# A change to a kernel

A Trainium2 kernel in Tile for eight cores. Each change is traced through the code before it is run; then its result is given, and at the end why.

## The inputs

From the reference program:

~~~python
D_MODEL = 2048
BATCH = 1
SEQ = 256
DEPTH = 1
MIX_WIDTH = D_MODEL
CHUNK = 128
SGU_HEADS = 8
SGU_WIDTH = MIX_WIDTH // 2
SGU_HEAD_DIM = SGU_WIDTH // SGU_HEADS
RET_HEADS = 8
RET_WIDTH = MIX_WIDTH - SGU_WIDTH
RET_HEAD_DIM = RET_WIDTH // RET_HEADS
IN_WIDTH = 2 * SGU_WIDTH + 4 * RET_WIDTH
D_FF = ((8 * D_MODEL // 3 + 255) // 256) * 256
ROPE_BASE = 10000.0
EPS = 1e-6
kernel_name = "hybrid_sgu_retention_block"
_first_inputs = setup_float32
_narrow_inputs = setup_float32
_drawn_inputs = setup_float32
def setup_float32(seed: int = 0) -> dict:
    key = jax.random.key(0)
    ks = jax.random.split(key, 18)
    f = jnp.float32
    n = lambda k, shape, s: jax.random.normal(k, shape, f) * s
    return {
        "x": jax.random.normal(ks[0], (BATCH, SEQ, D_MODEL), f),
        "norm1_g": 1.0 + n(ks[1], (DEPTH, D_MODEL), 0.02),
        "w_in": n(ks[2], (DEPTH, D_MODEL, IN_WIDTH), D_MODEL ** -0.5),
        "sgu_ln_g": 1.0 + n(ks[3], (DEPTH, SGU_HEADS, SGU_HEAD_DIM), 0.02),
        "sgu_ln_b": n(ks[4], (DEPTH, SGU_HEADS, SGU_HEAD_DIM), 0.02),
        "w_spatial": n(ks[5], (DEPTH, SGU_HEADS, CHUNK, CHUNK), CHUNK ** -0.5),
        "b_spatial": 1.0 + n(ks[6], (DEPTH, SGU_HEADS, CHUNK), 0.02),
        "ret_gn_g": 1.0 + n(ks[7], (DEPTH, RET_HEADS, RET_HEAD_DIM), 0.02),
        "ret_gn_b": n(ks[8], (DEPTH, RET_HEADS, RET_HEAD_DIM), 0.02),
        "w_out": n(ks[9], (DEPTH, MIX_WIDTH, D_MODEL), MIX_WIDTH ** -0.5),
        "norm2_g": 1.0 + n(ks[10], (DEPTH, D_MODEL), 0.02),
        "w_gate": n(ks[11], (DEPTH, D_MODEL, D_FF), D_MODEL ** -0.5),
        "w_up": n(ks[12], (DEPTH, D_MODEL, D_FF), D_MODEL ** -0.5),
        "w_down": n(ks[13], (DEPTH, D_FF, D_MODEL), D_FF ** -0.5),
        "final_norm_g": 1.0 + n(ks[14], (D_MODEL,), 0.02),
    }
def setup_float32(seed=0):
    import zlib
    import numpy as np
    out = dict(_first_inputs(seed))
    spreads = {}
    factors = {'sgu_ln_g': 7.903,
     'sgu_ln_b': 7.821,
     'b_spatial': 5.05,
     'ret_gn_g': 8.0,
     'ret_gn_b': 8.0,
     'norm2_g': 5.061,
     'final_norm_g': 2.783}
    for name, (base, spread) in spreads.items():
        noise = np.random.default_rng([zlib.crc32(name.encode()), seed]).standard_normal(out[name].shape)
        drawn = base * np.exp(spread * noise) if base else spread * noise
        out[name] = __import__('jax').numpy.asarray(drawn.astype(out[name].dtype))
    for name, factor in factors.items():
        out[name] = (out[name] * factor).astype(out[name].dtype)
    return out
def setup_float32(seed=0):
    out = dict(_narrow_inputs(seed))
    wider = {'sgu_ln_g': 4.13,
     'sgu_ln_b': 4.11,
     'b_spatial': 3.97,
     'ret_gn_g': 4.27,
     'ret_gn_b': 4.52,
     'final_norm_g': 3.13}
    for name, times in wider.items():
        mean = out[name].mean()
        out[name] = (mean + times * (out[name] - mean)).astype(out[name].dtype)
    return out
def setup_float32(seed=0):
    import zlib
    import numpy as np
    out = dict(_drawn_inputs(seed))
    spreads = {}
    factors = {}
    for name, (base, spread) in spreads.items():
        noise = np.random.default_rng([zlib.crc32(name.encode()), seed]).standard_normal(out[name].shape)
        drawn = base * np.exp(spread * noise) if base else spread * noise
        out[name] = __import__('jax').numpy.asarray(drawn.astype(out[name].dtype))
    for name, factor in factors.items():
        out[name] = (out[name] * factor).astype(out[name].dtype)
    return out
def setup_inputs():
    return {k: jnp.asarray(v).astype(jnp.bfloat16) for k, v in setup_float32(0).items()}
~~~

## The kernel

This version passes the check below.

~~~python
from contextlib import ExitStack
import numpy as np
import ml_dtypes
from concourse import mybir
import concourse.bass as bass
from concourse.replica_groups import get_cc_xor_peer_info
bf = mybir.dt.bfloat16
f32 = mybir.dt.float32
AF = mybir.ActivationFunctionType
OP = mybir.AluOpType
ET = mybir.EngineType
AX = mybir.AxisListType
ALL = ("core_a", "core_b", "hbm")
HEAD = ("core_b", "hbm", "core_a")
P = 128
EPS = 1e-6
D = 2048
FF = 704
def input_shard_spec():
    return {
        "x": (None, None, "core_a"),
        "norm1_g": (None, "core_a"),
        "w_in": (None, "core_a", None),
        "sgu_ln_g": (None, HEAD, None),
        "sgu_ln_b": (None, HEAD, None),
        "w_spatial": (None, HEAD, None, None),
        "b_spatial": (None, HEAD, None),
        "ret_gn_g": (None, HEAD, None),
        "ret_gn_b": (None, HEAD, None),
        "w_out": (None, None, ALL),
        "norm2_g": (None, ALL),
        "w_gate": (None, None, ALL),
        "w_up": (None, None, ALL),
        "w_down": (None, ALL, None),
    }
def _tables():
    b16 = ml_dtypes.bfloat16
    half = 64
    inv = 1.0 / (10000.0 ** (np.arange(half, dtype=np.float32) / half))
    ang = np.arange(256, dtype=np.float32)[:, None] * inv[None, :]
    cos, sin = np.cos(ang), np.sin(ang)
    cosd = np.concatenate([cos, cos], 1)
    sind = np.concatenate([-sin, sin], 1)
    rot = np.stack([cosd, sind], 0).reshape(2, 2, 128, 128).transpose(2, 0, 1, 3).reshape(128, 512)
    heads = np.array([2 * (r % 4) + r // 4 for r in range(8)], dtype=np.float64)
    lg = np.log(1.0 - np.exp2(-5.0 - heads))
    j = np.arange(128)[:, None]
    i = np.arange(256)[None, :]
    dec = np.where(i >= j, np.exp((i - j)[None] * lg[:, None, None]), 0.0) * 128.0 ** -0.5
    tril_t = np.arange(128)[:, None] <= np.arange(128)[None, :]
    misc = np.concatenate([rot, tril_t], 1)
    return misc.astype(b16), dec.astype(b16), np.eye(128).astype(b16)
def kernel(tc, ins, outs):
    nc = tc.nc
    sy, ac, ve, pe, gp = nc.sync, nc.scalar, nc.vector, nc.tensor, nc.gpsimd
    misc_np, dec_np, eye_np = _tables()
    misc_d = nc.inline_tensor(misc_np, name="misc_tab")
    dec_d = nc.inline_tensor(dec_np, name="dec_tab")
    eye_d = nc.inline_tensor(eye_np, name="eye_tab")
    with ExitStack() as st:
        sb = st.enter_context(tc.sbuf_pool(name="sb", bufs=1))
        ps = st.enter_context(tc.tile_pool(name="ps", bufs=1, space=bass.MemoryType.PSUM))
        def T(name, shape, dt=bf):
            return sb.tile(shape, dt, name=name)
        def bank(name, b, shape, dt=f32):
            return ps.tile(shape, dt, name=name, tag=f"bank{b}", bufs=1)
        def T2(name, shape, dt=bf):
            return [T(f"{name}{t}", shape, dt) for t in range(2)]
        rec1 = T("rec1", [P, 516])
        rec2 = T2("rec2", [P, 256])
        rec3 = T2("rec3", [P, 256])
        yg = T2("yg", [P, 8, 256])
        xg = T2("xg", [P, 8, 256])
        xs = T2("xs", [P, 8, 2])
        x1own = T2("x1own", [P, 256])
        dn = T2("dn", [P, 4, 8, 64])
        fin = T2("fin", [P, 4, 8, 64])
        shared = [rec1, *rec2, *rec3, *yg, *xg, *xs, *x1own, *dn, *fin]
        nsem = 5 + 2 + 2 + 2 + 2 + 8 + 8
        ac.preload_act_table(AF.Silu)
        warm = T("warm", [P, 512])
        ve.memset(warm[:], 0.0)
        nhalf = T("nhalf", [P, 2], f32)
        ve.memset(nhalf[:], -0.5)
        eps = T("eps", [P, 1], f32)
        ve.memset(eps[:], EPS)
        ones = T("ones", [1, P])
        ve.memset(ones[:], 1.0)
        cc = st.enter_context(tc.collective(replica_groups=[list(range(8))], shared_outs=[s[:] for s in shared], sems=nsem))
        sem = iter(list(cc.sems))
        st.enter_context(tc.manual_schedule(engines={ET.PE, ET.Activation, ET.DVE, ET.SP, ET.Pool}))
        pid_v = ve.partition_id()
        aa = ve.snap(pid_v // 4)
        rows = T("rows", [8, P])
        eye = T("eye", [P, P])
        xt = T("xt", [P, 2, 1024])
        sy.dma_start(out=rows[:], in_=ins["norm1_g"].rearrange("o (k p) -> (o k) p", p=P))
        sy.dma_start(out=eye[:], in_=eye_d[:, :])
        for t in range(2):
            ac.dma_start(out=xt[:, t, :], in_=ins["x"][0, t * P:(t + 1) * P, :])
        pid = sy.partition_id()
        jj = sy.snap(pid % 4)
        win = sb.tile([P, 6, 8, 256], bf, name="win", tag="win")
        wsrc = ins["w_in"].rearrange("o (k p) (g c) -> (o p) k g c", p=P, g=6)
        Q, K, VR, VS, G, U = 2, 3, 4, 1, 5, 0
        held = {}
        def after(event, dma):
            held.setdefault(event, []).append(dma)
        def happened(event, ins_):
            for d in held.pop(event, ()):
                tc.add_manual_dep(d.ins, ins_.ins.name, mybir.DependencyInfo(
                    mybir.DependencyClass.Sync, mybir.DependencyReason.SCHED_ONLY), reason=event)
        def load(out, in_):
            return sy.dma_start(out=out, in_=in_)
        def load_win(g):
            return load(win[:, g], wsrc[:, :, g, bass.ds(jj * 256, 256)])
        misc = T("misc", [P, 640])
        rot = misc[:, 0:512].rearrange("p (s t d) -> p s t d", s=2, t=2)
        tril = misc[:, 512:640]
        dec = T("dec", [P, 256])
        ws_raw = T("ws_raw", [P, P])
        bc = {n: T(n, [P, P]) for n in ("sgu_ln_g", "sgu_ln_b", "ret_gn_g", "ret_gn_b")}
        bsp = T("bsp", [1, P])
        n2rows = T("n2rows", [2, P])
        wout = T("wout", [P, 16, 256])
        wo_src = ins["w_out"].rearrange("o (k p) c -> (o p) k c", p=P)
        xres = T("xres", [P, 2, 256])
        wgu = T("wgu", [P, 16, 2 * FF])
        wg_src = ins["w_gate"].rearrange("o (k p) c -> (o p) k c", p=P)
        wu_src = ins["w_up"].rearrange("o (k p) c -> (o p) k c", p=P)
        wd = T("wd", [P, 6, D])
        def load_bc(n):
            return load(bc[n][:], ins[n][0, 0:1, :].to_broadcast([P, P]))
        load_win(Q)
        load_win(K)
        load_win(VR)
        load(misc[:], misc_d[:, :])
        load_win(VS)
        load(ws_raw[:], ins["w_spatial"][0, 0])
        load(dec[:], dec_d[bass.ds(pid, 1), :, :].rearrange("o p i -> (o p) i"))
        after("k1", load_win(G))
        load_win(U)
        for n in ("sgu_ln_g", "ret_gn_g", "ret_gn_b", "sgu_ln_b"):
            i = load_bc(n)
            if n == "sgu_ln_g":
                after("vs0", i)
        load(bsp[:], ins["b_spatial"][0, 0:1, :])
        for q in range(4):
            i = load(wout[:, 4 * q:4 * q + 4], wo_src[:, 4 * q:4 * q + 4])
            if q == 2:
                after("u0", i)
        load(xres[:], ins["x"].rearrange("o (t p) c -> (o p) t c", p=P)[:, :, bass.ds(jj * 256, 256)])
        load(n2rows[:], ins["norm2_g"].rearrange("o (k p) -> (o k) p", p=P))
        wgu_gate = {0: "u1", 1: "sc1", 2: "y1", 4: "x1"}
        for k in range(0, 16, 2):
            for h, src in enumerate((wg_src, wu_src)):
                i = load(wgu[:, k:k + 2, h * FF:(h + 1) * FF], src[:, k:k + 2, :])
                if k + h in wgu_gate:
                    after(wgu_gate[k + h], i)
        for f in range(6):
            n = 128 if f < 5 else 64
            load(wd[0:n, f, :], ins["w_down"][0, f * P:f * P + n, :])
        def rsqrt(out, in_):
            gp.tensor_tensor(out=out, in0=in_, in1=nhalf[:, 0:out.shape[1]], op=OP.pow)
        nwarm = [0]
        def keep_warm(b, n, w=512):
            nwarm[0] += 1
            a = bank(f"warm{nwarm[0]}", b, [P, 512])
            for _ in range(n):
                pe.matmul(a[:, 0:w], lhsT=warm[:, 0:P], rhs=warm[:, 0:w], start=True, stop=True)
        def swap(dst, pay):
            s = next(sem)
            for arm in tc.SwitchCoreId([ET.Pool], n=128):
                r = arm.logical % 8
                info = get_cc_xor_peer_info(arm.logical, 4, node_id_4=arm.node_id_4)
                cc.remote_dma(dst[:], pay[:, 1 - r // 4], remote_sem=s, pid=info.peer_pid,
                              routing_id=info.peer_routing_id, dma_engine_mask=info.peer_dma_mask)
                cc.wait_inc(s, bin(info.peer_dma_mask).count("1"), acquire=[dst[:]])
        def spread(dst, src, **kw):
            s = next(sem)
            inc = cc.remote_dma_broadcast_einops(dst, src, remote_sem=s, **kw)
            cc.wait_inc(s, inc, acquire=[dst])
        def mine(pay, at=0, n=256):
            return pay[:, bass.ds(aa, 1), at:at + n].rearrange("p o c -> p (o c)")
        keep_warm(7, 6)
        g1 = T("g1", [P, 8])
        prow = bank("prow", 4, [P, 8], bf)
        pe.transpose(out=prow[:], in_=rows[:], identity=eye[0:8, 0:8])
        ve.tensor_copy(out=g1[:], in_=prow[:])
        ssq = T("ssq", [P, 2], f32)
        xT = T2("xT", [P, 8, P])
        junk = T("junk", [P, 1024])
        for t in range(2):
            for h in range(2):
                px = bank(f"px{t}{h}", 2 * t + h, [P, 4, P], bf)
                for k in range(4):
                    pe.transpose(out=px[:, k], in_=xt[:, t, (4 * h + k) * P:(4 * h + k + 1) * P], identity=eye[:])
                ve.tensor_tensor(out=xT[t][:, 4 * h:4 * h + 4], in0=px[:],
                                 in1=g1[:, 4 * h:4 * h + 4].unsqueeze(2).to_broadcast([P, 4, P]), op=OP.mult)
            ac.activation(out=junk[:], in_=xt[:, t, :], func=AF.Square, accum_out=ssq[:, t:t + 1])
        pay1 = T("pay1", [P, 2, 516])
        pay2 = T2("pay2", [P, 2, 256])
        pay3 = T2("pay3", [P, 2, 256])
        hl = T("hl", [P, 4])
        ve.tensor_copy(out=hl[:, 0:2], in_=ssq[:])
        ve.tensor_tensor(out=hl[:, 2:4], in0=ssq[:], in1=hl[:, 0:2], op=OP.subtract)
        ve.tensor_copy(out=pay1[:, :, 512:516], in_=hl[:].unsqueeze(1).to_broadcast([P, 2, 4]))
        nproj = [0]
        def proj(g, t, pay, slot, between=None):
            a = bank(f"pj{g}{t}", nproj[0] % 4, [P, 256])
            nproj[0] += 1
            for k in range(8):
                if between is not None and k == 4:
                    between()
                pe.matmul(a[:], lhsT=xT[t][:, k], rhs=win[:, g, k, :], start=(k == 0), stop=(k == 7))
            o = pay[:, :, slot * P:(slot + 1) * P]
            i = a[:].rearrange("p (h c) -> p h c", h=2)
            return ac.copy(out=o, in_=i)
        rrs = T("rrs", [P, 2], f32)
        r2s = T("r2s", [P, 2], f32)
        tot = T("tot", [P, 2], f32)
        et = T("et", [P, 2], f32)
        rr = [rrs[:, t:t + 1] for t in range(2)]
        r2 = [r2s[:, t:t + 1] for t in range(2)]
        sqk = T2("sqk", [P, 2, P])
        t1_ = T2("t1_", [P, 2, P])
        t2_ = T2("t2_", [P, 2, P])
        qk = T2("qk", [P, 2, P])
        qkT = T2("qkT", [P, 2, P])
        sc = T2("sc", [P, 256])
        svv = T2("svv", [P, 2, P])
        on = T2("on", [P, P])
        sgu = T2("sgu", [P, 2, P])
        sl = T2("sl", [P, P])
        y = T2("y", [P, 2, P])
        yT = T2("yT", [P, 256])
        def rms_scale():
            ve.tensor_tensor(out=tot[:], in0=rec1[:, 512:514], in1=rec1[:, 514:516], op=OP.add)
            ve.tensor_tensor(out=tot[:], in0=tot[:], in1=ssq[:], op=OP.add)
            ve.tensor_scalar(out=tot[:], in0=tot[:], scalar1=1.0 / D, scalar2=EPS, op0=OP.mult, op1=OP.add)
            rsqrt(rrs[:], tot[:])
        def rms_more():
            ve.tensor_scalar(out=et[:], in0=tot[:], scalar1=EPS, scalar2=None, op0=OP.mult)
            ve.reciprocal(out=r2s[:], in_=tot[:])
        def rotary(t):
            ve.tensor_tensor(out=sqk[t][:].rearrange("p a c -> p (a c)"), in0=mine(pay1, t * 256, 256),
                             in1=rec1[:, t * 256:t * 256 + 256], op=OP.add)
            ve.tensor_tensor(out=t1_[t][:], in0=sqk[t][:], in1=rot[:, 0, t].unsqueeze(1).to_broadcast([P, 2, P]), op=OP.mult)
            ve.tensor_tensor(out=t2_[t][:, :, 0:64], in0=sqk[t][:, :, 64:128],
                             in1=rot[:, 1, t, 0:64].unsqueeze(1).to_broadcast([P, 2, 64]), op=OP.mult)
            ve.tensor_tensor(out=t2_[t][:, :, 64:128], in0=sqk[t][:, :, 0:64],
                             in1=rot[:, 1, t, 64:128].unsqueeze(1).to_broadcast([P, 2, 64]), op=OP.mult)
            ve.tensor_tensor(out=qk[t][:], in0=t1_[t][:], in1=t2_[t][:], op=OP.add)
        def qk_transpose(t):
            pq = bank(f"pq{t}", 6, [P, 2, P], bf)
            for a in range(2):
                pe.transpose(out=pq[:, a], in_=qk[t][:, a], identity=eye[:])
            ac.copy(out=qkT[t][:], in_=pq[:])
        psc = {}
        def scores(t):
            p = bank(f"psc{t}", 7, [P, 256])
            for u in range(t + 1):
                pe.matmul(p[:, u * P:(u + 1) * P], lhsT=qkT[u][:, 1], rhs=qkT[t][:, 0], start=True, stop=True)
            for u in range(t + 1):
                i = ve.scalar_tensor_tensor(out=sc[t][:, u * P:(u + 1) * P], in0=p[:, u * P:(u + 1) * P], scalar=r2[u],
                                        in1=dec[:, (t - u) * P:(t - u + 1) * P], op0=OP.mult, op1=OP.mult)
            happened(f"sc{t}", i)
        po = {}
        def retain(t):
            po[t] = bank(f"po{t}", 4, [P, P])
            for u in range(t + 1):
                pe.matmul(po[t][:], lhsT=sc[t][:, u * P:(u + 1) * P], rhs=svv[u][:, 0], start=(u == 0), stop=(u == t))
        def values(t):
            ve.tensor_tensor(out=svv[t][:].rearrange("p a c -> p (a c)"), in0=mine(pay2[t]), in1=rec2[t][:], op=OP.add)
        mvs, kns = {}, {}
        def norm_stats(name, t, src):
            stt = T(f"{name}_st{t}", [P, 6], f32)
            mv = mvs[name, t] = T(f"{name}_mv{t}", [P, 2], f32)
            k = kns[name, t] = T(f"{name}_k{t}", [P, 1], f32)
            ve.bn_stats(out=stt[:], in_=src)
            ve.bn_aggr(out=mv[:], in_=stt[:])
            ve.tensor_tensor(out=mv[:, 1:2], in0=mv[:, 1:2], in1=et[:, t:t + 1], op=OP.add)
            rsqrt(k[:], mv[:, 1:2])
        vg = T2("vg", [P, P])
        mg = T2("mg", [P, P])
        wk = T2("wk", [P, P])
        og = T2("og", [P, P])
        def spatial_gain(t):
            ve.tensor_tensor(out=vg[t][:], in0=svv[t][:, 1], in1=bc["sgu_ln_g"][:], op=OP.mult)
            ve.tensor_scalar(out=mg[t][:], in0=bc["sgu_ln_g"][:], scalar1=mvs["ln", t][:, 0:1], scalar2=-1.0, op0=OP.mult, op1=OP.mult)
        def spatial_scale(t):
            ve.tensor_scalar(out=wk[t][:], in0=wsT[:], scalar1=kns["ln", t][:], scalar2=None, op0=OP.mult)
        pmx = {}
        def mix(t):
            pmx[t] = bank(f"pmx{t}", 5, [P, P])
            pe.matmul(pmx[t][:], lhsT=bsp[:], rhs=ones[:], start=True, stop=False)
            pe.matmul(pmx[t][:], lhsT=wsT[:], rhs=bc["sgu_ln_b"][:], start=False, stop=False)
            pe.matmul(pmx[t][:], lhsT=wk[t][:], rhs=mg[t][:], start=False, stop=False)
            pe.matmul(pmx[t][:], lhsT=wk[t][:], rhs=vg[t][:], start=False, stop=True)
        def group_gain(t):
            ve.scalar_tensor_tensor(out=og[t][:], in0=po[t][:], scalar=mvs["gn", t][:, 0:1], in1=bc["ret_gn_g"][:],
                                    op0=OP.subtract, op1=OP.mult)
        def group_scale(t):
            ve.scalar_tensor_tensor(out=on[t][:], in0=og[t][:], scalar=kns["gn", t][:], in1=bc["ret_gn_b"][:],
                                    op0=OP.mult, op1=OP.add)
        def gates(t):
            ve.tensor_tensor(out=sgu[t][:].rearrange("p a c -> p (a c)"), in0=mine(pay3[t]), in1=rec3[t][:], op=OP.add)
            ac.activation(out=sl[t][:], in_=sgu[t][:, 0], func=AF.Silu, scale=rr[t])
            ve.scalar_tensor_tensor(out=y[t][:, 0], in0=sgu[t][:, 1], scalar=rr[t], in1=pmx[t][:], op0=OP.mult, op1=OP.mult)
            ve.tensor_tensor(out=y[t][:, 1], in0=on[t][:], in1=sl[t][:], op=OP.mult)
        def gather_y(t):
            py = [bank(f"py{t}{a}", 6 + a, [P, P], bf) for a in range(2)]
            for a in range(2):
                pe.transpose(out=py[a][:], in_=y[t][:, a], identity=eye[:])
            ac.copy(out=yT[t][:, 0:P], in_=py[0][:])
            happened(f"y{t}", ve.tensor_copy(out=yT[t][:, P:256], in_=py[1][:]))
            spread(yg[t][:], yT[t][:], repeat="R p f -> S p R f")
        proj(Q, 0, pay1, 0)
        proj(Q, 1, pay1, 2)
        proj(K, 0, pay1, 1)
        happened("k1", proj(K, 1, pay1, 3))
        swap(rec1, pay1)
        proj(VR, 0, pay2[0], 0)
        rms_scale()
        rotary(0)
        rms_more()
        happened("vs0", proj(VS, 0, pay2[0], 1))
        swap(rec2[0], pay2[0])
        proj(VR, 1, pay2[1], 0)
        qk_transpose(0)
        pws = bank("pws", 6, [P, P], bf)
        pe.transpose(out=pws[:], in_=ws_raw[:], identity=eye[:])
        wsT = T("wsT", [P, P])
        scores(0)
        ve.tensor_tensor(out=wsT[:], in0=pws[:], in1=tril, op=OP.mult)
        proj(G, 0, pay3[0], 0)
        values(0)
        norm_stats("ln", 0, svv[0][:, 1])
        spatial_gain(0)
        retain(0)
        happened("u0", proj(U, 0, pay3[0], 1))
        swap(rec3[0], pay3[0])
        norm_stats("gn", 0, po[0][:])
        group_gain(0)
        spatial_scale(0)
        rotary(1)
        proj(VS, 1, pay2[1], 1)
        swap(rec2[1], pay2[1])
        mix(0)
        group_scale(0)
        gates(0)
        proj(G, 1, pay3[1], 0)
        qk_transpose(1)
        happened("u1", proj(U, 1, pay3[1], 1, between=lambda: gather_y(0)))
        swap(rec3[1], pay3[1])
        scores(1)
        values(1)
        norm_stats("ln", 1, svv[1][:, 1])
        spatial_gain(1)
        pn2 = bank("pn2", 0, [P, 2], bf)
        pe.transpose(out=pn2[:], in_=n2rows[:], identity=eye[0:2, 0:2])
        g2 = T("g2", [P, 2], f32)
        ve.tensor_copy(out=g2[:], in_=pn2[:])
        pxr = bank("pxr", 2, [P, 2, 2, P], bf)
        for t in range(2):
            for m in range(2):
                pe.transpose(out=pxr[:, t, m], in_=xres[:, t, m * P:(m + 1) * P], identity=eye[:])
        xresT = T("xresT", [P, 2, 2, P])
        xresG = T("xresG", [P, 2, 2, P], f32)
        ac.copy(out=xresT[:], in_=pxr[:])
        for m in range(2):
            ve.tensor_scalar(out=xresG[:, :, m], in0=xresT[:, :, m], scalar1=g2[:, m:m + 1], scalar2=None, op0=OP.mult)
        retain(1)
        norm_stats("gn", 1, po[1][:])
        group_gain(1)
        spatial_scale(1)
        x1T = T2("x1T", [P, 2, P])
        x1b = T2("x1b", [P, 256])
        payx = T2("payx", [P, 2, P])
        pays = T2("pays", [P, 2])
        sx = T2("sx", [P, 1], f32)
        hr = [(h % 2) * 4 + h // 2 for h in range(8)]
        pout = {}
        def out_proj(t):
            pout[t] = [bank(f"pout{t}{m}", 1 + 2 * m, [P, P]) for m in range(2)]
            for m in range(2):
                for k in range(16):
                    pe.matmul(pout[t][m][:], lhsT=wout[:, k, m * P:(m + 1) * P], rhs=yg[t][:, hr[k % 8], (k // 8) * P:(k // 8 + 1) * P],
                              start=(k == 0), stop=(k == 15))
                i = ve.scalar_tensor_tensor(out=payx[t][:, m], in0=pout[t][m][:], scalar=g2[:, m:m + 1], in1=xresG[:, t, m],
                                            op0=OP.mult, op1=OP.add)
            happened(f"x{t}", i)
            spread(xg[t][:], payx[t][:].rearrange("p m c -> p (m c)"), repeat="R p f -> S p R f")
        def residual(t):
            for m in range(2):
                ve.tensor_tensor(out=x1T[t][:, m], in0=pout[t][m][:], in1=xresT[:, t, m], op=OP.add)
            pxx = bank(f"pxx{t}", 2 * t, [P, 256], bf)
            for m in range(2):
                pe.transpose(out=pxx[:, m * P:(m + 1) * P], in_=x1T[t][:, m], identity=eye[:])
            ac.copy(out=x1b[t][:], in_=pxx[:])
            ac.activation(out=junk[:, 0:256], in_=x1b[t][:], func=AF.Square, accum_out=sx[t][:])
            ve.tensor_copy(out=pays[t][:, 0:1], in_=sx[t][:])
            ve.tensor_tensor(out=pays[t][:, 1:2], in0=sx[t][:], in1=pays[t][:, 0:1], op=OP.subtract)
            spread(x1own[t][:], x1b[t][:], rearrange="R (S t) c -> S (R t) c")
            spread(xs[t][:], pays[t][:], repeat="R p f -> S p R f")
        keep_warm(1, 3)
        out_proj(0)
        mix(1)
        group_scale(1)
        gates(1)
        gather_y(1)
        residual(0)
        gu = [[bank(f"gu{t}{c}", (4, 5, 6, 7, 0, 2)[3 * t + c], [P, 512]) for c in range(3)] for t in range(2)]
        rf = T2("rf", [P, 1], f32)
        fs = T2("fs", [P, 1], f32)
        def gate_up(t, k):
            for c in range(3):
                w = min(512, 2 * FF - c * 512)
                pe.matmul(gu[t][c][:, 0:w], lhsT=xg[t][:, k // 2, (k % 2) * P:(k % 2 + 1) * P],
                          rhs=wgu[:, k, c * 512:c * 512 + w], start=(k == 0), stop=(k == 15))
        def ffn_scale(t):
            ve.tensor_reduce(out=fs[t][:], in_=xs[t][:], axis=AX.XY, op=OP.add)
            ve.tensor_scalar(out=fs[t][:], in0=fs[t][:], scalar1=1.0 / D, scalar2=EPS, op0=OP.mult, op1=OP.add)
            rsqrt(rf[t][:], fs[t][:])
        sg = T2("sg", [P, FF])
        at = T2("at", [P, FF])
        aT = T2("aT", [P, 6, P])
        gfin = T("gfin", [P, 256])
        def activate(t):
            ac.activation(out=sg[t][:, 0:512], in_=gu[t][0][:], func=AF.Silu, scale=rf[t][:])
            ac.activation(out=sg[t][:, 512:FF], in_=gu[t][1][:, 0:192], func=AF.Silu, scale=rf[t][:])
            ve.scalar_tensor_tensor(out=at[t][:, 0:320], in0=gu[t][1][:, 192:512], scalar=rf[t][:], in1=sg[t][:, 0:320], op0=OP.mult, op1=OP.mult)
            ve.scalar_tensor_tensor(out=at[t][:, 320:FF], in0=gu[t][2][:, 0:384], scalar=rf[t][:], in1=sg[t][:, 320:FF], op0=OP.mult, op1=OP.mult)
        def transpose_a(t):
            pa = bank(f"pa{t}", 1, [P, 6, P], bf)
            for f in range(6):
                n = 128 if f < 5 else 64
                pe.transpose(out=pa[0:n, f], in_=at[t][:, f * P:f * P + n], identity=eye[:])
            ve.tensor_copy(out=aT[t][:, 0:3], in_=pa[:, 0:3])
            ac.copy(out=aT[t][:, 3:5], in_=pa[:, 3:5])
            ac.copy(out=aT[t][0:64, 5], in_=pa[0:64, 5])
        def down(t, n, b):
            a = bank(f"dp{t}{n}", b, [P, 8, 64])
            pd = T(f"pd{t}{n}", [P, 8, 64])
            for f in range(6):
                r = 128 if f < 5 else 64
                pe.matmul(a[:], lhsT=aT[t][0:r, f], rhs=wd[0:r, f].rearrange("p (g n c) -> p g n c", g=8, n=4)[:, :, n],
                          start=(f == 0), stop=(f == 5))
            ac.copy(out=pd[:], in_=a[:])
            spread(dn[t][:, n], pd[:], rearrange="R (S t) g c -> S (g t) R c")
        pf = {}
        x2 = T2("x2", [P, 4, 64])
        late = sb.tile([P, 5, D], bf, name="late", tag="win")
        fg = [late[:, t] for t in range(2)]
        ob = [late[:, 2 + t] for t in range(2)]
        gfull = late[:, 4].rearrange("p (g n c) -> p g n c", g=8, n=4)
        load(late[:, 4], ins["final_norm_g"].rearrange("(o c) -> o c", o=1).to_broadcast([P, D]))
        ss = T2("ss", [P, 4], f32)
        sv = T2("sv", [P, 1], f32)
        kf = T2("kf", [P, 1], f32)
        def combine(t, n):
            if n == 0:
                pf[t] = bank(f"pf{t}", 1 if t == 0 else 5, [P, 4, 64])
            p = pf[t][:, n]
            pe.matmul(p, lhsT=eye[:], rhs=x1own[t][:, n * 64:(n + 1) * 64], start=True, stop=False)
            for r in range(8):
                pe.matmul(p, lhsT=eye[:], rhs=dn[t][:, n, r], start=False, stop=(r == 7))
            i = ve.tensor_copy(out=x2[t][:, n], in_=p)
            if (t, n) == (1, 3):
                happened("o0", i)
            spread(fin[t][:, n], x2[t][:, n], repeat="R (g t) c -> S (R t) g c", sizes={"g": 8, "t": 16})
        def collect(t, n):
            ac.activation(out=junk[:, 0:512], in_=fin[t][:, n].rearrange("p g c -> p (g c)"), func=AF.Square, accum_out=ss[t][:, n:n + 1])
            ve.tensor_tensor(out=fg[t].rearrange("p (g n c) -> p g n c", g=8, n=4)[:, :, n], in0=fin[t][:, n], in1=gfull[:, :, n], op=OP.mult)
        def finish(t):
            ve.tensor_reduce(out=sv[t][:], in_=ss[t][:], axis=AX.X, op=OP.add)
            ac.activation(out=sv[t][:], in_=sv[t][:], func=AF.Sqrt, scale=1.0 / D, bias=eps[:])
            ve.reciprocal(out=kf[t][:], in_=sv[t][:])
            f = fg[t]
            ve.tensor_scalar(out=ob[t][:, 0:1536], in0=f[:, 0:1536], scalar1=kf[t][:], scalar2=None, op0=OP.mult)
            ac.activation(out=ob[t][:, 1536:D], in_=f[:, 1536:D], func=AF.Copy, scale=kf[t][:])
            after(f"o{t}", sy.dma_start(out=outs[0][0, t * P:(t + 1) * P, :], in_=ob[t]))
        gate_up(0, 0)
        gate_up(0, 1)
        out_proj(1)
        residual(1)
        gate_up(0, 2)
        gate_up(0, 3)
        for k in range(4):
            gate_up(1, k)
        ffn_scale(0)
        ffn_scale(1)
        n1 = 4
        for k in range(4, 16):
            gate_up(0, k)
            if k in (4, 6, 7, 8, 9, 10, 11, 13):
                gate_up(1, n1)
                n1 += 1
        activate(0)
        for k in range(n1, 16):
            if k == 15:
                transpose_a(0)
            gate_up(1, k)
        activate(1)
        banks = [4, 5, 6, 3, 7, 0, 2, 4]
        seq = [(t, n) for t in range(2) for n in range(4)]
        for i, (t, n) in enumerate(seq):
            down(t, n, banks[i])
            if i == 1:
                transpose_a(1)
                ac.preload_act_table(AF.Sqrt)
            if i >= 1:
                combine(*seq[i - 1])
            if i >= 2:
                collect(*seq[i - 2])
            if i == 5:
                finish(0)
        combine(1, 3)
        for n in range(2, 4):
            collect(1, n)
        finish(1)
~~~

## The check

Each version is built for the chip and then run in the instruction-level simulator with its race detector on. The run must end, and the outputs must be finite and agree with the reference within bounds. A version can fail by a data race, a semaphore race, a deadlock, NaN or inf, wrong values, a read of memory that it has not written, or a refusal by the build. The simulator fills memory that was never written with NaN and refuses most reads of bytes that still belong to an earlier tile. Tile gives a tile its slot at its first write; tiles of one tag take their slots in the order in which the code first writes them, while other ready work may be reordered; a deadlock over slots is found when the kernel is built. The race detector takes semaphore waits and drains, with what follows from them, as order. Queue order serves between TensorE's matmuls and transposes, except in the row-tile case below; on another engine it does not order a compute instruction's write after an earlier compute instruction's read, whatever the distance. It also counts as data races, when nothing orders them, two engines on one PSUM bank and 32-partition quadrant, reads included; two matmuls from different row tiles of one tiling mode into one bank and quadrant; and two Pool instructions in which different Q7 cores both read or both write the same 16 partitions, the cores being counted from each operand's start partition. A wait on an engine's compute instruction covers its earlier compute instructions. Most reads of SBUF or PSUM bytes last written under another tensor's name are refused, padding included.

## Change 1, to the kernel above

~~~diff
--- before.py
+++ after.py
@@ -31,7 +31,7 @@
         "norm2_g": (None, ALL),
         "w_gate": (None, None, ALL),
         "w_up": (None, None, ALL),
-        "w_down": (None, ALL, None),
+        "w_down": (None, None, ALL),
     }
 def _tables():
     b16 = ml_dtypes.bfloat16
@@ -71,12 +71,12 @@
         rec3 = T2("rec3", [P, 256])
         yg = T2("yg", [P, 8, 256])
         xg = T2("xg", [P, 8, 256])
-        xs = T2("xs", [P, 8, 2])
-        x1own = T2("x1own", [P, 256])
-        dn = T2("dn", [P, 4, 8, 64])
-        fin = T2("fin", [P, 4, 8, 64])
-        shared = [rec1, *rec2, *rec3, *yg, *xg, *xs, *x1own, *dn, *fin]
-        nsem = 5 + 2 + 2 + 2 + 2 + 8 + 8
+        xs = T2("xs", [P, 8, 1], f32)
+        ag = [[T(f"ag{t}{i}", [P, 8, 256]) for i in range(3)] for t in range(2)]
+        fin = [[T("fin00", [P, 8, 256])], [T(f"fin1{h}", [P, 8, P]) for h in range(2)]]
+        fs2 = [[T(f"fs2{t}{h}", [P, 8, 1], f32) for h in range(t + 1)] for t in range(2)]
+        shared = [rec1, *rec2, *rec3, *yg, *xg, *xs, *ag[0], *ag[1], *fin[0], *fin[1], *fs2[0], *fs2[1]]
+        nsem = len(shared)
         ac.preload_act_table(AF.Silu)
         warm = T("warm", [P, 512])
         ve.memset(warm[:], 0.0)
@@ -86,6 +86,11 @@
         ve.memset(eps[:], EPS)
         ones = T("ones", [1, P])
         ve.memset(ones[:], 1.0)
+        onesf = T("onesf", [P, P], f32)
+        ve.memset(onesf[:], 1.0)
+        act = [[T(f"act{t}{i}", [P, 256]) for i in range(3)] for t in range(2)]
+        for t in range(2):
+            ve.memset(act[t][2][64:P, P:256], 0.0)
         cc = st.enter_context(tc.collective(replica_groups=[list(range(8))], shared_outs=[s[:] for s in shared], sems=nsem))
         sem = iter(list(cc.sems))
         st.enter_context(tc.manual_schedule(engines={ET.PE, ET.Activation, ET.DVE, ET.SP, ET.Pool}))
@@ -128,7 +133,7 @@
         wgu = T("wgu", [P, 16, 2 * FF])
         wg_src = ins["w_gate"].rearrange("o (k p) c -> (o p) k c", p=P)
         wu_src = ins["w_up"].rearrange("o (k p) c -> (o p) k c", p=P)
-        wd = T("wd", [P, 6, D])
+        wd = T("wd", [P, 6, 8, 256])
         def load_bc(n):
             return load(bc[n][:], ins[n][0, 0:1, :].to_broadcast([P, P]))
         load_win(Q)
@@ -157,9 +162,10 @@
                 i = load(wgu[:, k:k + 2, h * FF:(h + 1) * FF], src[:, k:k + 2, :])
                 if k + h in wgu_gate:
                     after(wgu_gate[k + h], i)
+        wd_src = ins["w_down"].rearrange("o (r q) c -> (o q) r c", r=8)
         for f in range(6):
             n = 128 if f < 5 else 64
-            load(wd[0:n, f, :], ins["w_down"][0, f * P:f * P + n, :])
+            load(wd[0:n, f], wd_src[f * P:f * P + n])
         def rsqrt(out, in_):
             gp.tensor_tensor(out=out, in0=in_, in1=nhalf[:, 0:out.shape[1]], op=OP.pow)
         nwarm = [0]
@@ -377,7 +383,6 @@
         x1T = T2("x1T", [P, 2, P])
         x1b = T2("x1b", [P, 256])
         payx = T2("payx", [P, 2, P])
-        pays = T2("pays", [P, 2])
         sx = T2("sx", [P, 1], f32)
         hr = [(h % 2) * 4 + h // 2 for h in range(8)]
         pout = {}
@@ -399,123 +404,119 @@
                 pe.transpose(out=pxx[:, m * P:(m + 1) * P], in_=x1T[t][:, m], identity=eye[:])
             ac.copy(out=x1b[t][:], in_=pxx[:])
             ac.activation(out=junk[:, 0:256], in_=x1b[t][:], func=AF.Square, accum_out=sx[t][:])
-            ve.tensor_copy(out=pays[t][:, 0:1], in_=sx[t][:])
-            ve.tensor_tensor(out=pays[t][:, 1:2], in0=sx[t][:], in1=pays[t][:, 0:1], op=OP.subtract)
-            spread(x1own[t][:], x1b[t][:], rearrange="R (S t) c -> S (R t) c")
-            spread(xs[t][:], pays[t][:], repeat="R p f -> S p R f")
-        keep_warm(1, 3)
+            spread(xs[t][:], sx[t][:], repeat="R p f -> S p R f")
+        keep_warm(3, 3)
         out_proj(0)
         mix(1)
         group_scale(1)
         gates(1)
         gather_y(1)
         residual(0)
-        gu = [[bank(f"gu{t}{c}", (4, 5, 6, 7, 0, 2)[3 * t + c], [P, 512]) for c in range(3)] for t in range(2)]
+        gu = [[bank(f"gu{t}{i}", (4, 5, 6, 7, 0, 2)[3 * t + i], [P, 4, P]) for i in range(3)] for t in range(2)]
         rf = T2("rf", [P, 1], f32)
         fs = T2("fs", [P, 1], f32)
+        diag = T2("diag", [P, P], f32)
+        rfb = T2("rfb", [P, P], f32)
+        wgu_h = wgu[:].rearrange("p k (h c) -> p k h c", h=2)
+        def unit(t, i, j, k):
+            if i < 2:
+                w = wgu_h[:, k, j // 2, (2 * i + j % 2) * P:(2 * i + j % 2 + 1) * P]
+            elif j == 1:
+                w = wgu_h[:, k, :, 640:704]
+            else:
+                w = wgu_h[:, k, j // 2, 512:640]
+            pe.matmul(gu[t][i][:, j], lhsT=w, rhs=xg[t][:, k // 2, (k % 2) * P:(k % 2 + 1) * P], start=(k == 0), stop=(k == 15))
         def gate_up(t, k):
-            for c in range(3):
-                w = min(512, 2 * FF - c * 512)
-                pe.matmul(gu[t][c][:, 0:w], lhsT=xg[t][:, k // 2, (k % 2) * P:(k % 2 + 1) * P],
-                          rhs=wgu[:, k, c * 512:c * 512 + w], start=(k == 0), stop=(k == 15))
-        def ffn_scale(t):
+            for i in range(3):
+                for j in range(4 if i < 2 else 3):
+                    unit(t, i, j, k)
+        def ffn_scale(t, b):
             ve.tensor_reduce(out=fs[t][:], in_=xs[t][:], axis=AX.XY, op=OP.add)
             ve.tensor_scalar(out=fs[t][:], in0=fs[t][:], scalar1=1.0 / D, scalar2=EPS, op0=OP.mult, op1=OP.add)
             rsqrt(rf[t][:], fs[t][:])
-        sg = T2("sg", [P, FF])
-        at = T2("at", [P, FF])
-        aT = T2("aT", [P, 6, P])
-        gfin = T("gfin", [P, 256])
-        def activate(t):
-            ac.activation(out=sg[t][:, 0:512], in_=gu[t][0][:], func=AF.Silu, scale=rf[t][:])
-            ac.activation(out=sg[t][:, 512:FF], in_=gu[t][1][:, 0:192], func=AF.Silu, scale=rf[t][:])
-            ve.scalar_tensor_tensor(out=at[t][:, 0:320], in0=gu[t][1][:, 192:512], scalar=rf[t][:], in1=sg[t][:, 0:320], op0=OP.mult, op1=OP.mult)
-            ve.scalar_tensor_tensor(out=at[t][:, 320:FF], in0=gu[t][2][:, 0:384], scalar=rf[t][:], in1=sg[t][:, 320:FF], op0=OP.mult, op1=OP.mult)
-        def transpose_a(t):
-            pa = bank(f"pa{t}", 1, [P, 6, P], bf)
-            for f in range(6):
-                n = 128 if f < 5 else 64
-                pe.transpose(out=pa[0:n, f], in_=at[t][:, f * P:f * P + n], identity=eye[:])
-            ve.tensor_copy(out=aT[t][:, 0:3], in_=pa[:, 0:3])
-            ac.copy(out=aT[t][:, 3:5], in_=pa[:, 3:5])
-            ac.copy(out=aT[t][0:64, 5], in_=pa[0:64, 5])
-        def down(t, n, b):
-            a = bank(f"dp{t}{n}", b, [P, 8, 64])
-            pd = T(f"pd{t}{n}", [P, 8, 64])
-            for f in range(6):
-                r = 128 if f < 5 else 64
-                pe.matmul(a[:], lhsT=aT[t][0:r, f], rhs=wd[0:r, f].rearrange("p (g n c) -> p g n c", g=8, n=4)[:, :, n],
-                          start=(f == 0), stop=(f == 5))
-            ac.copy(out=pd[:], in_=a[:])
-            spread(dn[t][:, n], pd[:], rearrange="R (S t) g c -> S (g t) R c")
-        pf = {}
-        x2 = T2("x2", [P, 4, 64])
+            ve.tensor_scalar(out=diag[t][:], in0=eye[:], scalar1=rf[t][:], scalar2=None, op0=OP.mult)
+            p = bank(f"prf{t}", b, [P, P])
+            pe.matmul(p[:], lhsT=onesf[:], rhs=diag[t][:], start=True, stop=True)
+            ve.tensor_copy(out=rfb[t][:], in_=p[:])
+        gs = [[T(f"gs{t}{i}", [P, 2, P]) for i in range(3)] for t in range(2)]
+        uh = T2("uh", [64, P])
+        def activate(t, i):
+            p, s = gu[t][i], gs[t][i]
+            ve.tensor_tensor(out=s[:], in0=p[:, 0:2], in1=rfb[t][:].unsqueeze(1).to_broadcast([P, 2, P]), op=OP.mult)
+            if i == 2:
+                ac.copy(out=uh[t][:], in_=p[64:P, 1])
+            ac.activation(out=s[:], in_=s[:], func=AF.Silu)
+            a = act[t][i][:].rearrange("p (j c) -> p j c", j=2)
+            if i < 2:
+                ve.tensor_tensor(out=a, in0=s[:], in1=p[:, 2:4], op=OP.mult)
+            else:
+                ve.tensor_tensor(out=a[:, 0], in0=s[:, 0], in1=p[:, 2], op=OP.mult)
+                ve.tensor_tensor(out=a[0:64, 1], in0=s[0:64, 1], in1=uh[t][:], op=OP.mult)
+            spread(ag[t][i][:], act[t][i][:], repeat="R p f -> S p R f")
+        x2 = T2("x2", [P, 256])
+        s2 = [[T(f"s2{t}{h}", [P, 1], f32) for h in range(2)] for t in range(2)]
         late = sb.tile([P, 5, D], bf, name="late", tag="win")
         fg = [late[:, t] for t in range(2)]
         ob = [late[:, 2 + t] for t in range(2)]
-        gfull = late[:, 4].rearrange("p (g n c) -> p g n c", g=8, n=4)
+        gfull = late[:, 4].rearrange("p (r c) -> p r c", r=8)
         load(late[:, 4], ins["final_norm_g"].rearrange("(o c) -> o c", o=1).to_broadcast([P, D]))
-        ss = T2("ss", [P, 4], f32)
+        ss = T2("ss", [P, 2], f32)
         sv = T2("sv", [P, 1], f32)
         kf = T2("kf", [P, 1], f32)
-        def combine(t, n):
-            if n == 0:
-                pf[t] = bank(f"pf{t}", 1 if t == 0 else 5, [P, 4, 64])
-            p = pf[t][:, n]
-            pe.matmul(p, lhsT=eye[:], rhs=x1own[t][:, n * 64:(n + 1) * 64], start=True, stop=False)
-            for r in range(8):
-                pe.matmul(p, lhsT=eye[:], rhs=dn[t][:, n, r], start=False, stop=(r == 7))
-            i = ve.tensor_copy(out=x2[t][:, n], in_=p)
-            if (t, n) == (1, 3):
+        def down(t, h, b):
+            w = 256 if t == 0 else 128
+            c = slice(h * w, h * w + w)
+            a = bank(f"dp{t}{h}", b, [P, w])
+            for f in range(6):
+                n = 128 if f < 5 else 64
+                for r in range(8):
+                    pe.matmul(a[:], lhsT=ag[t][f // 2][0:n, r, (f % 2) * P:(f % 2 + 1) * P], rhs=wd[0:n, f, r, c],
+                              start=(f == 0 and r == 0), stop=(f == 5 and r == 7))
+            i = ve.scalar_tensor_tensor(out=x2[t][:, c], in0=a[:], scalar=rf[t][:], in1=x1b[t][:, c], op0=OP.mult, op1=OP.add)
+            if t == 1 and h == 1:
                 happened("o0", i)
-            spread(fin[t][:, n], x2[t][:, n], repeat="R (g t) c -> S (R t) g c", sizes={"g": 8, "t": 16})
-        def collect(t, n):
-            ac.activation(out=junk[:, 0:512], in_=fin[t][:, n].rearrange("p g c -> p (g c)"), func=AF.Square, accum_out=ss[t][:, n:n + 1])
-            ve.tensor_tensor(out=fg[t].rearrange("p (g n c) -> p g n c", g=8, n=4)[:, :, n], in0=fin[t][:, n], in1=gfull[:, :, n], op=OP.mult)
+            spread(fin[t][h][:], x2[t][:, c], repeat="R p f -> S p R f")
+            ac.activation(out=junk[:, 0:w], in_=x2[t][:, c], func=AF.Square, accum_out=s2[t][h][:])
+            spread(fs2[t][h][:], s2[t][h][:], repeat="R p f -> S p R f")
+        def collect(t, h):
+            w = 256 if t == 0 else 128
+            ve.tensor_reduce(out=ss[t][:, h:h + 1], in_=fs2[t][h][:], axis=AX.XY, op=OP.add)
+            ve.tensor_tensor(out=fg[t].rearrange("p (r c) -> p r c", r=8)[:, :, h * w:h * w + w], in0=fin[t][h][:],
+                             in1=gfull[:, :, h * w:h * w + w], op=OP.mult)
         def finish(t):
-            ve.tensor_reduce(out=sv[t][:], in_=ss[t][:], axis=AX.X, op=OP.add)
+            ve.tensor_reduce(out=sv[t][:], in_=ss[t][:, 0:t + 1], axis=AX.X, op=OP.add)
             ac.activation(out=sv[t][:], in_=sv[t][:], func=AF.Sqrt, scale=1.0 / D, bias=eps[:])
             ve.reciprocal(out=kf[t][:], in_=sv[t][:])
             f = fg[t]
             ve.tensor_scalar(out=ob[t][:, 0:1536], in0=f[:, 0:1536], scalar1=kf[t][:], scalar2=None, op0=OP.mult)
             ac.activation(out=ob[t][:, 1536:D], in_=f[:, 1536:D], func=AF.Copy, scale=kf[t][:])
             after(f"o{t}", sy.dma_start(out=outs[0][0, t * P:(t + 1) * P, :], in_=ob[t]))
+        held_k = 2
         gate_up(0, 0)
         gate_up(0, 1)
         out_proj(1)
         residual(1)
-        gate_up(0, 2)
-        gate_up(0, 3)
-        for k in range(4):
-            gate_up(1, k)
-        ffn_scale(0)
-        ffn_scale(1)
-        n1 = 4
-        for k in range(4, 16):
+        for k in range(2, 16):
             gate_up(0, k)
-            if k in (4, 6, 7, 8, 9, 10, 11, 13):
-                gate_up(1, n1)
-                n1 += 1
-        activate(0)
-        for k in range(n1, 16):
-            if k == 15:
-                transpose_a(0)
-            gate_up(1, k)
-        activate(1)
-        banks = [4, 5, 6, 3, 7, 0, 2, 4]
-        seq = [(t, n) for t in range(2) for n in range(4)]
-        for i, (t, n) in enumerate(seq):
-            down(t, n, banks[i])
-            if i == 1:
-                transpose_a(1)
-                ac.preload_act_table(AF.Sqrt)
-            if i >= 1:
-                combine(*seq[i - 1])
-            if i >= 2:
-                collect(*seq[i - 2])
-            if i == 5:
-                finish(0)
-        combine(1, 3)
-        for n in range(2, 4):
-            collect(1, n)
+            if k == 6:
+                ffn_scale(0, 1)
+            if k == 10:
+                ffn_scale(1, 3)
+            if k in (9, 11):
+                gate_up(1, (k - 9) // 2)
+        for i in range(3):
+            activate(0, i)
+        for i in range(3):
+            for j in range(4 if i < 2 else 3):
+                for k in range(held_k, 16):
+                    unit(1, i, j, k)
+            activate(1, i)
+        ac.preload_act_table(AF.Sqrt)
+        down(0, 0, 4)
+        down(1, 0, 5)
+        collect(0, 0)
+        finish(0)
+        down(1, 1, 6)
+        collect(1, 0)
+        collect(1, 1)
         finish(1)
~~~

### Trace

1. The hunks in order.
 - `w_down` is sharded by column instead of by row.
 - `xs` becomes f32 [P,8,1]. `dn` and `x1own` go. `ag` (six [P,8,256]), a new `fin` and `fs2` come, and `nsem = len(shared)`.
 - `onesf`, `act` and a memset of `act[t][2][64:P, P:256]` are added.
 - `wd` becomes [P,6,8,256], loaded through `wd_src`.
 - `pays` goes, and `xs` is filled from `sx`. `keep_warm` moves from bank 1 to bank 3.
 - `gu` tiles become [P,4,P] in the same banks 4,5,6,7,0,2, filled by `unit`, with weights stationary.
 - `ffn_scale` adds `diag`, `prf{t}` (banks 1 and 3) and `rfb`. `activate` writes `gs`, `uh`, `act` and spreads `ag`.
 - `down` uses banks 4,5,6. `combine` and `transpose_a` go; `collect` and `finish` are rewritten. The main loop interleaves units.

2. Semaphores. `shared` holds rec1 1, rec2 2, rec3 2, yg 2, xg 2, xs 2, ag 6, fin 3, fs2 3, which is 23. The uses are swap 5, gather_y 2, out_proj 2, residual 2, activate 6, and `down` three calls with two spreads each, 6, also 23. Each transfer has its own semaphore and its own wait. This closes.

3. Space. Added per partition: ag 24576, act 3072, gs 3072, diag 1024, rfb 1024, onesf 512, uh 512, about 33 KiB. Removed: dn 8192, x1own 1024, sg and at 5632, aT 3072, gfin 512, pd 8192, about 26 KiB. `fin` and `wd` keep their sizes. Growth is about 7 KiB. The large buffers (wgu 45056, win, wd and ag 24576 each, wout, yg, xg and fin 8192 each, xt 4096) come to about 152 KiB; with the smaller tiles the total likely stays under about 208 KiB.

4. Down weights. The local shard is [5632,256]; `"o (r q) c -> (o q) r c"` with r=8 gives row r*704+q at [q,r]. Sender r of `ag` holds hidden columns r*704 to r*704+703, since `w_gate` is split over `ALL` in the same rank order that `xg` uses with `k // 2`. For f=5, `wd[0:64, 5]` meets `ag[t][2][0:64, r, 128:256]`, the q values 640 to 703. The indices agree.

5. Is every byte that is sent written? `act[t][2]` columns 128:256 get partitions 0:64 from `a[0:64, 1]` and 64:128 from the memset; columns 0:128 are written whole. For i=2, j=1 the lhsT `wgu_h[:, k, :, 640:704]` is 2 by 64, so gate lands on partitions 0:64 and up on 64:128, and `uh` moves up to partition 0. Slot j=3 of `gu[t][2]` is neither written nor read. No unwritten read.

6. Scale. `rfb` is ones.T @ diag, hence rf of the token in every row, applied to gate only. Up is left unscaled, and `down` multiplies by `rf[t]` per token row. Algebra closes.

7. Banks. `prf0` follows `pout10` on bank 1, read by `residual(1)` before k=6; `prf1` follows `pout11` on bank 3. `gu1` banks 7, 0, 2 come after py, `pxx0` and `pxx1`, all read earlier. `dp00`, `dp10`, `dp11` on 4, 5, 6 come after all three `activate(0, i)`. Tile orders successive holders of a tag, so no collision and no slot cycle appears.

8. Now the accumulation groups in one bank. `gu[0][0]` is [P,4,P] f32, 4*128*4 = 2048 bytes, one whole bank. `gate_up(0, 0)` issues j=0,1,2,3 with `start=(k == 0)`, so four starts hit bank 4, each on 128 columns and all four quadrants. Does the second start harm the first group? The PSUM page of the Trainium skill says a first matmul clears the written bits over the whole 2 KiB bank on the quadrants it writes, and leaves the data.

9. By hand, k=0. j=0 start: writes columns 0:128, bits set. j=1 start: clears every bit of the bank, sets 128:256. j=2 start: clears again, sets 256:384. j=3 start: clears again, sets 384:512. After k=0 only j=3's bits stand, while the data of all four are present.

10. k=1: `unit(0, 0, 0, 1)` has start False and meets clear bits on 0:128. The skill states that such a matmul overwrites and sets the bit. The k=0 product of j=0 is lost; likewise j=1 and j=2. j=3 meets set bits and adds. From k=2 to k=15 all four add. So j=0,1,2 sum k=1 to 15 only. Banks 5 and 6 behave alike; in bank 6, with three units, j=0 and j=1 lose k=0.

11. Does t=1 escape through its i, j, k nest? `gate_up(1, 0)` at k=9 and `gate_up(1, 1)` at k=11 run first with the same j order, so k=0 starts all four before k=1 returns. The nest from `held_k` = 2 then adds to sums already short. The same loss follows.

12. Did the earlier form have this? There one matmul of width 512 (384 in the third bank) covered all that the bank held with one start, so no second group was open. The removed `combine` put four groups in one bank, but each ended before the next started, and a finished group needs no bits. Neither form shows that open groups are safe.

13. Size of the error. The missing k=0 is 128 of 2048 contraction rows, about a quarter of the standard deviation of each affected gate or up value. Slots j=0,1 are hit in every bank, and up slot j=2 in the first two. `norm2_g` is near 5, so the feed-forward term is large in `x2`. The outputs stay finite.

14. Remaining places. `fin` and `fs2` are read in `collect` after their waits, and `ss[t][:, 0:t + 1]` reads just the columns written. `held["o0"]` is set in `finish(0)` and met in `down(1, 1, 6)`, as a later dependency. The fp32 `prf` matmul fits a bank.

15. Weighing. No race, cycle, unwritten read or illegal operand was found. The lost k=0 products occur on every schedule, since TensorE matmuls run in issue order and the starts precede k=1. The forecast is finite but wrong values.

Verdict before the run: it gives wrong values (chance of passing: 4 in 100).

### Result

The version was refused by the build.

~~~text
AssertionError: matmul: the stationary operand (lhsT) lowers to [[22528, 128], [704, 2], [1, 64]], which must be a [K, M] pattern with exactly one free dimension (got 3 dims including the partition dim); slice or rearrange lhsT so its free dims merge (the compiler back end: "RHS AP can only have one free dimension")
~~~

## Trying a fix

The build refuses the slice `wgu_h[:, k, :, 640:704]`, which `unit` hands over as lhsT for i=2, j=1. The numbers are its pattern: partition step 16*1408 = 22528 over 128, step 704 over the two halves, step 1 over 64. With a gap of 704 the two free dimensions cannot merge; the change introduced this slice, and step 5 passed it. For one matmul the gate and up tails must lie side by side. Storing up columns 640:704 first in the up half gives one run, 640:768, and keeps one matmul per unit; the other up columns then start at 768. No other printed lhsT has two free dimensions. Steps 8 to 11 already found the second fault, several starts in one bank while its groups are open; only j=0 may start there.

~~~diff
--- before.py
+++ after.py
@@ -160,5 +160,9 @@
         for k in range(0, 16, 2):
             for h, src in enumerate((wg_src, wu_src)):
-                i = load(wgu[:, k:k + 2, h * FF:(h + 1) * FF], src[:, k:k + 2, :])
+                if h == 0:
+                    i = load(wgu[:, k:k + 2, 0:FF], src[:, k:k + 2, :])
+                else:
+                    load(wgu[:, k:k + 2, FF:FF + 64], src[:, k:k + 2, 640:704])
+                    i = load(wgu[:, k:k + 2, FF + 64:2 * FF], src[:, k:k + 2, 0:640])
                 if k + h in wgu_gate:
                     after(wgu_gate[k + h], i)
@@ -418,13 +422,8 @@
         diag = T2("diag", [P, P], f32)
         rfb = T2("rfb", [P, P], f32)
-        wgu_h = wgu[:].rearrange("p k (h c) -> p k h c", h=2)
         def unit(t, i, j, k):
-            if i < 2:
-                w = wgu_h[:, k, j // 2, (2 * i + j % 2) * P:(2 * i + j % 2 + 1) * P]
-            elif j == 1:
-                w = wgu_h[:, k, :, 640:704]
-            else:
-                w = wgu_h[:, k, j // 2, 512:640]
-            pe.matmul(gu[t][i][:, j], lhsT=w, rhs=xg[t][:, k // 2, (k % 2) * P:(k % 2 + 1) * P], start=(k == 0), stop=(k == 15))
+            c = (j // 2) * (FF + 64) + (2 * i + j % 2) * P
+            pe.matmul(gu[t][i][:, j], lhsT=wgu[:, k, c:c + P], rhs=xg[t][:, k // 2, (k % 2) * P:(k % 2 + 1) * P],
+                      start=(k == 0 and j == 0), stop=(k == 15))
         def gate_up(t, k):
             for i in range(3):
~~~

Every weight slice is now 128 adjacent columns: the gate ones start at 0 to 512, the joint tail at 640, the up ones at 768 to 1280, ending at 1408. One start per bank clears all its bits; the other slots overwrite at k=0 and then add. Space and the collective semaphore count stay the same, with eight more local loads. The main risk is a further fault in the rewritten tail, which the early refusal hid. Chance of passing: 72 in 100.

The patched version stopped with an error in the simulator.

~~~text
concourse.bass_interp.WorkerFailure: Worker process crashed during simulation: 5 (exit code 1), 7 (exit code 1), 8 (exit code 1)
Worker 5 raised RuntimeError: I-2186: start=False matmul into gu00_1901 outside an open accumulation group in that PSUM bank (none started, already stopped, or the data belongs to another group): missing start=True?
(The other workers' errors are in this exception's `raised`, and on stderr.)
~~~

### A second try, on top of the first

The layout fault is gone: the build now passes. The first try fell short on the groups. `gu00` is the tile of t=0, i=0. One start, that of j=0 at k=0, opened a group, and every later unit joined it with start=False. The simulator does not accept this as an open group: either j=1 at k=0 has none of its own, or j=0's stop at k=15 closed it before j=1 came; the message offers both and does not decide. Separate starts under the k-outer order would lose the k=0 products again. Each unit therefore gets its own start and stop, with no other group open in the bank. That takes j outside k for both t. All units must then follow `out_proj(1)`, because the weight load for k=4 waits for its event `x1`.

~~~diff
--- before.py
+++ after.py
@@ -425,8 +425,8 @@
             c = (j // 2) * (FF + 64) + (2 * i + j % 2) * P
             pe.matmul(gu[t][i][:, j], lhsT=wgu[:, k, c:c + P], rhs=xg[t][:, k // 2, (k % 2) * P:(k % 2 + 1) * P],
-                      start=(k == 0 and j == 0), stop=(k == 15))
-        def gate_up(t, k):
-            for i in range(3):
-                for j in range(4 if i < 2 else 3):
+                      start=(k == 0), stop=(k == 15))
+        def gate_up(t, i):
+            for j in range(4 if i < 2 else 3):
+                for k in range(16):
                     unit(t, i, j, k)
         def ffn_scale(t, b):
@@ -491,23 +491,14 @@
             ac.activation(out=ob[t][:, 1536:D], in_=f[:, 1536:D], func=AF.Copy, scale=kf[t][:])
             after(f"o{t}", sy.dma_start(out=outs[0][0, t * P:(t + 1) * P, :], in_=ob[t]))
-        held_k = 2
-        gate_up(0, 0)
-        gate_up(0, 1)
         out_proj(1)
         residual(1)
-        for k in range(2, 16):
-            gate_up(0, k)
-            if k == 6:
-                ffn_scale(0, 1)
-            if k == 10:
-                ffn_scale(1, 3)
-            if k in (9, 11):
-                gate_up(1, (k - 9) // 2)
+        for i in range(3):
+            gate_up(0, i)
+            if i < 2:
+                ffn_scale(i, 1 + 2 * i)
         for i in range(3):
             activate(0, i)
         for i in range(3):
-            for j in range(4 if i < 2 else 3):
-                for k in range(held_k, 16):
-                    unit(1, i, j, k)
+            gate_up(1, i)
             activate(1, i)
         ac.preload_act_table(AF.Sqrt)
~~~

Each unit sums all sixteen k between its own start and stop, so a later start in the bank meets only finished groups, as in `scores`, which the passing kernel already runs. No unit precedes `out_proj(1)`, so the gated weight load cannot form a cycle. Both `ffn_scale` calls still precede their `activate`, on banks 1 and 3 after `residual(1)`. What remains is a fault in the rewritten tail that no run has reached yet. Chance of passing: 78 in 100.

The patched version passed the check.

The first try's run shows that the refused slice is gone, since that version reached the simulator; the last run shows that the group error is gone as well. The patched version was not run on a chip. The patch cures both. It gives up the k-outer order, two k steps before `out_proj(1)` and the interleaved t=1 units. "only j=0 may start there" is too strong: every unit now starts. In "a gap of 704", 704 is the step between the two runs of 64; the gap between them is 640 columns.

## Why change 1 failed

The build's message gives the rule: lhsT must be [K, M] with exactly one free dimension. Before the change, lhsT was a run of 128 contiguous columns of `xg`, and `wgu` was the moving operand, so the split tails never had to be stationary.

The second rule is that of the PSUM page: a start clears the written bits of its whole bank on the quadrants it writes, so a group still open there loses its partial sum. One matmul per bank and k had protected these lines. With j outside k, each group is finished before the next start, and a finished sum needs no bits.

The first try's single start per bank fits that page too: slots with clear bits overwrite at k=0 and then add. The simulator asks for more, an open group of its own reckoning around each start=False matmul.

On a chip. The build refuses this version, so no program exists and nothing reaches a chip.

The trace in hindsight. Step 5 went wrong. It quoted `wgu_h[:, k, :, 640:704]`, called it "2 by 64", and asked only where gate and up would land. Step 15 then stated that no "illegal operand was found", although no step had tested the shape of lhsT. The trace names no rule on this; the message supplies it.

Steps 8 to 11 found a second fault that the PSUM page supports. No run shown tested it as written: the build refused that version, and the first try had already changed its starts. The patched version removes the condition by finishing each group before the next starts. The forecast of wrong values failed because a refusal by the build precedes any values. In step 3, the growth of 33 less 26 KiB stands.

To carry over. When a change gives a matmul a new stationary operand, write out its [step, count] list and check that the free dimensions merge into one, before tracing the accumulation.
